# A change to a kernel

A Trainium2 kernel in Tile. Each change is traced through the code before it is run; then its result is given, and at the end why.

## The inputs

From the reference program:

~~~python
D_MODEL = 1024
BATCH = 1
SEQ = 512
DEPTH = 1
D_MIX = D_MODEL
D_A = D_MIX // 2
D_B = D_MIX - D_A
HEAD_DIM = 64
H_A = D_A // HEAD_DIM
H_B = D_B // HEAD_DIM
N_KV = 2
GQA = H_B // N_KV
D_KV = N_KV * HEAD_DIM
CHUNK = 128
CMP_BLOCK = 32
CMP_STRIDE = 16
CMP_HIDDEN = 256
SEL_BLOCK = 64
N_SELECT = 16
WINDOW = 512
Q_BLOCK = 128
N_GATES = 3
D_IN = 2 * D_A + D_B + 6 * D_KV + N_GATES * H_B
D_FF = int(math.ceil(8 * D_MODEL / 3 / 256)) * 256
EPS = 1e-6
NEG = -1e30
FORCE = 1e4
kernel_name = "hybrid_gmlp_nsa_parallel_heads"
_first_inputs = setup_inputs
_narrow_inputs = setup_inputs
~~~

The reference program's inputs, by name, type and shape:

~~~text
x: float32 [1, 512, 1024]
norm_mix_w: float32 [1, 1024]
w_in: float32 [1, 1024, 2328]
gmlp_norm_w: float32 [1, 512]
gmlp_ws: float32 [1, 8, 128, 128]
gmlp_bs: float32 [1, 8, 128]
cmp_pos_k: float32 [1, 32, 64]
cmp_pos_v: float32 [1, 32, 64]
cmp_k_w1: float32 [1, 2048, 256]
cmp_k_w2: float32 [1, 256, 64]
cmp_v_w1: float32 [1, 2048, 256]
cmp_v_w2: float32 [1, 256, 64]
gate_b: float32 [1, 24]
out_norm_a_w: float32 [1, 512]
out_norm_b_w: float32 [1, 512]
w_o: float32 [1, 1024, 1024]
norm_ffn_w: float32 [1, 1024]
w_gate: float32 [1, 1024, 2816]
w_up: float32 [1, 1024, 2816]
w_down: float32 [1, 2816, 1024]
final_norm_w: float32 [1024]
~~~

## The kernel

This version passes the check below. Lines that stand in the diff are not repeated here, as marked.

~~~python
from contextlib import ExitStack
import concourse.bass as bass
import concourse.tile as tile
from concourse import mybir
from concourse.masks import make_identity
from concourse._compat import with_exitstack
F32 = mybir.dt.float32
F32R = mybir.dt.float32r
AF = mybir.ActivationFunctionType
OP = mybir.AluOpType
AX = mybir.AxisListType
PSUM = bass.MemoryType.PSUM
EPS = 1e-6
NEG = -8e30
BIG = 3e38
P = 128
S = 512
NT = S // P
DM = 1024
KD = DM // P
DA = 512
HD = 64
NH = 8
NKV = 2
NCMP = 31
DFF = 2816
NFB = DFF // P
# ... lines 28 to 33 stand in the diff
    tc: tile.TileContext,
    x, norm_mix_w, w_in, gmlp_norm_w, gmlp_ws, gmlp_bs,
    cmp_pos_k, cmp_pos_v, cmp_k_w1, cmp_k_w2, cmp_v_w1, cmp_v_w2,
    gate_b, out_norm_a_w, out_norm_b_w, w_o, norm_ffn_w,
    w_gate, w_up, w_down, final_norm_w,
    out,
):
    nc = tc.nc
# ... lines 42 to 57 stand in the diff
        nc.vector.tensor_tensor(out=o, in0=a, in1=hi.bitcast(F32), op=OP.subtract)
    def copy_a(o, a):
# ... lines 60 to 77 stand in the diff
        nc.tensor.matmul(ps, lhsT=sl, rhs=mh, start=False, stop=last)
    def bcast_row(vec, n, name, tag=None):
# ... lines 80 to 98 stand in the diff
    nc.vector.memset(ones, 1.0)
    mhalf = cp.tile([P, 1], F32, name="mhalf")
    nc.vector.memset(mhalf, -0.5)
    maskw = cp.tile([P, S], F32, name="maskw")
    nc.gpsimd.memset(maskw, 0.0)
    nc.gpsimd.affine_select(out=maskw[:, S - P:], in_=maskw[:, S - P:], compare_op=OP.is_ge, fill=NEG,
                            base=0, pattern=[[-1, P]], channel_multiplier=1)
    cmask = cp.tile([P, NT, 32], F32, name="cmask")
    nc.gpsimd.memset(cmask, 0.0)
    nc.gpsimd.affine_select(out=cmask, in_=cmask, compare_op=OP.is_ge, fill=NEG,
                            base=-31, pattern=[[P, NT], [-16, 32]], channel_multiplier=1)
    valid = cp.tile([P, 1], F32, name="valid")
    nc.gpsimd.memset(valid, 1.0)
    nc.gpsimd.affine_select(out=valid, in_=valid, compare_op=OP.is_ge, fill=0.0,
                            base=-31, pattern=[[0, 1]], channel_multiplier=1)
# ... lines 114 to 169 stand in the diff
            for par in range(2):
                base = z[rows, par:par + 1]
# ... lines 172 to 230 stand in the diff
                nc.tensor.matmul(kc, lhsT=w2_sb[:, c], rhs=hid[:, c].rearrange("p (h n) -> p h n", h=NKV),
                                 start=(c == 0), stop=(c == 1))
            for par in range(2):
                A = KC[:, :, par, par * HD:par * HD + NCMP]
                B = KC[:, :, par, par * HD + 32:par * HD + 32 + NCMP]
                copy_a(A[0:HD], kc)
                copy_a(B[HD:P], kc)
                sub(A[HD:P], kc, A[0:HD])
                sub(B[0:HD], kc, A[0:HD])
        else:
            vc = cps[:NCMP, :, 0:HD]
            for h in range(NKV):
                for c in range(2):
                    nc.tensor.matmul(vc[:, h], lhsT=hid[:, c, h * NCMP:(h + 1) * NCMP], rhs=w2_sb[:, c],
# ... lines 245 to 250 stand in the diff
    nc.gpsimd.memset(gw.bitcast(F32), 0.0)
# ... lines 252 to 358 stand in the diff
        nc.vector.tensor_reduce(out=mx, in_=s, op=OP.max, axis=AX.X)
        nc.vector.tensor_tensor(out=s, in0=s, in1=mx.unsqueeze(2).to_broadcast([P, NH, 32]), op=OP.subtract)
        nc.scalar.activation(s, s, AF.Exp, scale=0.125)
        sm = small([P, NH], f"smc{i}", "smc")
        nc.vector.tensor_reduce(out=sm, in_=s, op=OP.add, axis=AX.X)
        nc.vector.reciprocal(sm, sm)
        if i == 0:
# ... lines 366 to 414 stand in the diff
                PT = t4([P, 2, S], F32R, f"PT_{name}")
                copy_a(PT[:rows, 0], ptf)
# ... lines 417 to 532 stand in the diff
        "gate_b", "out_norm_a_w", "out_norm_b_w", "w_o", "norm_ffn_w",
        "w_gate", "w_up", "w_down", "final_norm_w"]
_OUTS = [((1, 512, 1024), "float32")]
def kernel(**inputs):
    import numpy as _np
    import concourse.bacc as _bacc
    import concourse.tile as _tile
    from concourse import mybir as _mybir
    from concourse.bass_utils import run_bass_kernel_spmd as _run
    nc = _bacc.Bacc("TRN2", target_bir_lowering=False, num_devices=1)
    arrays, args = {}, []
    for name in _INS:
        a = _np.ascontiguousarray(inputs[name])
        arrays[f"in_{name}_dram"] = a
        args.append(nc.dram_tensor(f"in_{name}_dram", a.shape, _mybir.dt.from_np(a.dtype), kind="ExternalInput").ap())
    for i, (shape, dtype) in enumerate(_OUTS):
        dt = _mybir.dt.from_np(_np.dtype(dtype))
        args.append(nc.dram_tensor(f"out_{i}_dram", shape, dt, kind="ExternalOutput").ap())
    with _tile.TileContext(nc) as tc:
        hybrid_gmlp_nsa_kernel(tc, *args)
    r = _run(nc, [arrays], core_ids=[0])
    return r.results[0]["out_0_dram"]
~~~

## The check

Each version is built for the chip and then run in the instruction-level simulator with its race detector on. The run must end, and the outputs must be finite and agree with the reference within bounds. A version can fail by a data race, a semaphore race, a deadlock, NaN or inf, wrong values, a read of memory that it has not written, or a refusal by the build. The simulator fills memory that was never written with NaN and refuses most reads of bytes that still belong to an earlier tile. Tile gives a tile its slot at its first write; tiles of one tag take their slots in the order in which the code first writes them, while other ready work may be reordered; a deadlock over slots is found when the kernel is built. The race detector takes semaphore waits and drains, with what follows from them, as order. Queue order serves between TensorE's matmuls and transposes, except in the row-tile case below; on another engine it does not order a compute instruction's write after an earlier compute instruction's read, whatever the distance. It also counts as data races, when nothing orders them, two engines on one PSUM bank and 32-partition quadrant, reads included; two matmuls from different row tiles of one tiling mode into one bank and quadrant; and two Pool instructions in which different Q7 cores both read or both write the same 16 partitions, the cores being counted from each operand's start partition. A wait on an engine's compute instruction covers its earlier compute instructions. Most reads of SBUF or PSUM bytes last written under another tensor's name are refused, padding included.

## Change 1, to the kernel above

~~~diff
--- before.py
+++ after.py
@@ -28,6 +28,7 @@
 C_U, C_V, C_Q, C_KC, C_KS, C_KW, C_G = 0, 512, 1024, 1536, 1792, 2048, 2304
 NG = 24
 FFN_GROUPS = (12, 10)
+NBIG, NP, NRAW, NSPL, T4, T2 = 11, 3, 3, 4, 3, 5
 @with_exitstack
 def hybrid_gmlp_nsa_kernel(
     ctx: ExitStack,
@@ -42,16 +43,16 @@
     x, out = x[0], out[0]
     w_in, w_o, w_gate, w_up, w_down = w_in[0], w_o[0], w_gate[0], w_up[0], w_down[0]
     cp = ctx.enter_context(tc.tile_pool(name="consts", bufs=1))
-    bp = ctx.enter_context(tc.tile_pool(name="big", bufs=7))
+    bp = ctx.enter_context(tc.tile_pool(name="big", bufs=NBIG))
     wp = ctx.enter_context(tc.tile_pool(name="weights", bufs=2))
     tp = ctx.enter_context(tc.tile_pool(name="temps", bufs=3))
     sp = ctx.enter_context(tc.tile_pool(name="small", bufs=4))
-    def big(shape, dt, name):
-        return bp.tile(shape, dt, tag="big", name=name)
+    def b8(shape, dt, name):
+        return bp.tile(shape, dt, tag="b8", name=name)
     def t4(shape, dt, name):
-        return tp.tile(shape, dt, tag="t4", name=name, bufs=3)
+        return tp.tile(shape, dt, tag="t4", name=name, bufs=T4)
     def t2(shape, dt, name):
-        return tp.tile(shape, dt, tag="t2", name=name, bufs=4)
+        return tp.tile(shape, dt, tag="t2", name=name, bufs=T2)
     def small(shape, name, tag, bufs=4):
         return sp.tile(shape, F32, name=name, tag=tag, bufs=bufs)
     def sub(o, a, hi):
@@ -60,18 +61,18 @@
         nc.scalar.activation(o, a, AF.Copy)
     def scale_p(o, a, s):
         nc.gpsimd.tensor_scalar(out=o, in0=a, scalar1=s, scalar2=1.0, op0=OP.mult, op1=OP.mult)
-    def load_unit(parts, shape, name):
-        raw = wp.tile([P, *shape], F32, tag="wr", name=f"{name}_r")
-        for dst, src in parts:
-            nc.sync.dma_start(dst(raw), src)
-        hi = wp.tile([P, *shape], F32R, tag="wh", name=f"{name}_h")
-        lo = wp.tile([P, *shape], F32R, tag="wl", name=f"{name}_l")
-        copy_a(hi, raw)
-        sub(lo, raw, hi)
-        return hi, lo
+    def load_raw(src, shape, name):
+        raw = wp.tile([P, *shape], F32, tag="wr", name=f"{name}_r", bufs=NRAW)
+        nc.sync.dma_start(raw, src)
+        return raw
+    def split(raw, shape, name):
+        w = wp.tile([P, 2, *shape], F32R, tag="ws", name=f"{name}_s", bufs=NSPL)
+        copy_a(w[:, 0], raw)
+        sub(w[:, 1], raw, w[:, 0])
+        return w[:, 0], w[:, 1]
     def load_cols(w, r0, nk, c0, n, name):
         src = w[r0:r0 + nk * P, c0:c0 + n].rearrange("(k p) f -> p k f", p=P)
-        return load_unit([(lambda r: r, src)], [nk, n], name)
+        return split(load_raw(src, [nk, n], name), [nk, n], name)
     def mm3(ps, sh, sl, mh, ml, first, last):
         nc.tensor.matmul(ps, lhsT=sh, rhs=mh, start=first, stop=False)
         nc.tensor.matmul(ps, lhsT=sh, rhs=ml, start=False, stop=False)
@@ -80,19 +81,24 @@
         t = cp.tile([P, DM if tag else n], F32, name=name, tag=tag or name)[:, :n]
         nc.sync.dma_start(t, bass.AP(tensor=vec.tensor, offset=vec.offset, ap=[[0, P], [1, n]]))
         return t
-    x_sb = big([P, NT, DM], F32, "x_sb")
-    for t in range(NT):
-        nc.sync.dma_start(x_sb[:, t], x[t * P:(t + 1) * P])
+    x_sb = [b8([P, 2, DM], F32, f"x_sb{t}") for t in range(2)]
+    def xt(t):
+        return x_sb[t // 2][:, t % 2]
     wrow = t4([1, DM], F32, "wrow")
     nc.scalar.dma_start(wrow, norm_mix_w)
-    u_kcvc = load_cols(w_in, 0, KD, C_KC, 256, "w_kcvc")
+    wv_raw = []
+    for t in range(NT):
+        nc.sync.dma_start(xt(t), x[t * P:(t + 1) * P])
+        if t < NRAW:
+            wv_raw.append(load_raw(w_in[t * 256:(t + 1) * 256, C_V:C_V + 512].rearrange("(k p) f -> p k f", p=P),
+                                   [2, 512], f"wv{t}"))
     vec = cp.tile([80, P], F32, name="vec")
-    nc.scalar.dma_start(vec[0:4], out_norm_a_w[0].rearrange("(k p) -> k p", p=P))
-    nc.scalar.dma_start(vec[4:8], out_norm_b_w[0].rearrange("(k p) -> k p", p=P))
-    nc.scalar.dma_start(vec[8:16], gmlp_bs[0])
+    nc.gpsimd.dma_start(vec[0:4], out_norm_a_w[0].rearrange("(k p) -> k p", p=P))
+    nc.gpsimd.dma_start(vec[4:8], out_norm_b_w[0].rearrange("(k p) -> k p", p=P))
+    nc.gpsimd.dma_start(vec[8:16], gmlp_bs[0])
     for r0, pos in ((16, cmp_pos_k), (48, cmp_pos_v)):
         for c in range(2):
-            nc.scalar.dma_start(vec[r0:r0 + 32, c * HD:(c + 1) * HD], pos[0])
+            nc.gpsimd.dma_start(vec[r0:r0 + 32, c * HD:(c + 1) * HD], pos[0])
     ident = cp.tile([P, P], F32, name="ident")
     make_identity(nc, ident)
     ones = cp.tile([1, P], F32, name="ones")
@@ -114,56 +120,86 @@
     def rstd_of(ssq, n, name):
         ms = small([P, 1], f"ms_{name}", "ms", 8)
         nc.vector.tensor_scalar(out=ms, in0=ssq, scalar1=1.0 / n, scalar2=EPS, op0=OP.mult, op1=OP.add)
-        r = sp.tile([P, 1], F32, name=f"rstd_{name}", tag="rstd", bufs=8)
+        r = small([P, 1], f"rstd_{name}", "rstd", 8)
         nc.gpsimd.tensor_tensor(out=r, in0=ms, in1=mhalf, op=OP.pow)
         return r
     def square_sum(src, junk, name):
-        acc = sp.tile([P, 1], F32, name=f"ssq_{name}", tag="ssq", bufs=8)
+        acc = small([P, 1], f"ssq_{name}", "ssq", 8)
         nc.scalar.activation(junk, src, AF.Square, accum_out=acc)
         return acc
-    def norm_transpose(pool, tag, bufs, x_t, ssq, wb, dst_h, dst_l, t, name):
+    def norm_transpose(x_t, ssq, wb, xs, dst_h, dst_l, t, name):
         r = rstd_of(ssq, DM, name)
-        xs = t4([P, DM], F32, f"xs_{name}")
         for hf in range(2):
             c = slice(hf * 512, hf * 512 + 512)
-            nc.vector.scalar_tensor_tensor(out=xs[:, c], in0=x_t[:, c], scalar=r, in1=wb[hf],
+            nc.vector.scalar_tensor_tensor(out=xs[:, c], in0=x_t[:, c], scalar=r, in1=wb[:, c],
                                            op0=OP.mult, op1=OP.mult)
-            pt = pool.tile([P, 4, P], F32, tag=tag, name=f"pt_{name}_{hf}", bufs=bufs)
+            pt = bank("T", [P, 4, P], f"pt_{name}_{hf}")
             for k in range(4):
                 nc.tensor.transpose(pt[:, k], xs[:, (hf * 4 + k) * P:(hf * 4 + k + 1) * P], ident)
-            d = (slice(None), slice(hf * 4, hf * 4 + 4), slice(t * P, (t + 1) * P))
-            copy_a(dst_h[d], pt)
-            sub(dst_l[d], pt, dst_h[d])
+            d = (slice(None), slice(None), slice(t * P, (t + 1) * P))
+            copy_a(dst_h[hf][d], pt)
+            sub(dst_l[hf][d], pt, dst_h[hf][d])
     zp = tc.tile_pool(name="ps_z", bufs=1, space=PSUM, reuse_waits="tile")
     ps = zp.__enter__()
-    def bank(tag, bufs, shape, name):
-        return ps.tile(shape, F32, tag=tag, name=name, bufs=bufs)
-    wps = [bank("M", 5, [P, 512], f"wps{h}") for h in range(2)]
+    NB = {"M": 2, "S": 2, "T": 3, "O": 1, "G": 4, "D": 4}
+    def bank(tag, shape, name):
+        return ps.tile(shape, F32, tag=tag, name=name, bufs=NB[tag])
+    wbn = cp.tile([P, DM], F32, name="wbn", tag="wb")
     for h in range(2):
-        nc.tensor.matmul(wps[h], lhsT=ones, rhs=wrow[:, h * 512:h * 512 + 512], start=True, stop=True)
-    hT_h = big([P, KD, S], F32R, "hT_h")
-    hT_l = big([P, KD, S], F32R, "hT_l")
-    for t in range(NT):
-        junk = t4([P, DM], F32, f"junk{t}")
-        ssq = square_sum(x_sb[:, t], junk, f"x{t}")
-        norm_transpose(ps, "T", 3, x_sb[:, t], ssq, wps, hT_h, hT_l, t, f"x{t}")
-    vps = bank("T", 3, [P, 512], "vps")
+        wps = bank("S", [P, 512], f"wps{h}")
+        nc.tensor.matmul(wps, lhsT=ones, rhs=wrow[:, h * 512:h * 512 + 512], start=True, stop=True)
+        copy_a(wbn[:, h * 512:h * 512 + 512], wps)
+    hTh = [b8([P, 4, S], F32R, f"hTh{a}") for a in range(2)]
+    hTl = [b8([P, 4, S], F32R, f"hTl{a}") for a in range(2)]
+    for t in range(NT):
+        xs = t4([P, DM], F32, f"xs{t}")
+        ssq = square_sum(xt(t), xs, f"x{t}")
+        norm_transpose(xt(t), ssq, wbn, xs, hTh, hTl, t, f"x{t}")
+    def tokmajor(c0, name, tags, raws=()):
+        zs = [bank(tags[t], [P, 512], f"z_{name}{t}") for t in range(NT)]
+        units = []
+        for g in range(4):
+            if g < len(raws):
+                units.append(split(raws[g], [2, 512], f"w{name}{g}"))
+            else:
+                units.append(load_cols(w_in, g * 256, 2, c0, 512, f"w{name}{g}"))
+        for t in range(NT):
+            ts = slice(t * P, (t + 1) * P)
+            for g, (hi, lo) in enumerate(units):
+                for k in range(2):
+                    kk = g * 2 + k
+                    mm3(zs[t], hTh[kk // 4][:, kk % 4, ts], hTl[kk // 4][:, kk % 4, ts], hi[:, k], lo[:, k],
+                        kk == 0, kk == KD - 1)
+        return zs
+    vnh = b8([P, NT, DA], F32R, "vnh")
+    vnl = b8([P, NT, DA], F32R, "vnl")
+    zs = tokmajor(C_V, "v", "MMSS", wv_raw)
+    gwb = bcast_row(gmlp_norm_w, DA, "gwb", tag="wb2")
+    for t, z in enumerate(zs):
+        gv = t2([P, DA], F32, f"gv{t}")
+        nc.scalar.activation(gv, z, AF.Gelu_apprx_tanh)
+        vf = t2([P, DA], F32, f"vf{t}")
+        ssq = square_sum(gv, vf, f"v{t}")
+        r = rstd_of(ssq, DA, f"v{t}")
+        nc.vector.scalar_tensor_tensor(out=vf, in0=gv, scalar=r, in1=gwb, op0=OP.mult, op1=OP.mult)
+        copy_a(vnh[:, t], vf)
+        sub(vnl[:, t], vf, vnh[:, t])
+    vps = bank("T", [P, 512], "vps")
     nc.tensor.transpose(vps[:, :80], vec, ident[:80, :80])
     vecT = cp.tile([P, 80], F32, name="vecT")
     copy_a(vecT, vps[:, :80])
     w_a, w_b, bsT = vecT[:, 0:4], vecT[:, 4:8], vecT[:, 8:16]
     pos = {"k": vecT[:, 16:48], "v": vecT[:, 48:80]}
-    def fblock(unit, c0, name):
-        hi, lo = unit
-        z = bank("M", 5, [P, S], f"z_{name}")
+    def fblock(c0, name):
+        hi, lo = load_cols(w_in, 0, KD, c0, P, f"w_{name}")
+        z = bank("M", [P, S], f"z_{name}")
         for k in range(KD):
-            mm3(z, hi[:, k, c0:c0 + P], lo[:, k, c0:c0 + P], hT_h[:, k], hT_l[:, k], k == 0, k == KD - 1)
+            mm3(z, hi[:, k], lo[:, k], hTh[k // 4][:, k % 4], hTl[k // 4][:, k % 4], k == 0, k == KD - 1)
         return z
     NX = NKV * NCMP
-    X2b = big([P, 2, 16, 2, NX], F32R, "X2")
     X2 = {}
-    for kv_i, nm in enumerate(("k", "v")):
-        z = fblock(u_kcvc, kv_i * P, f"c{nm}")
+    def blocks(nm, c0):
+        z = fblock(c0, f"c{nm}")
         xf = t4([P, 16, NKV, NCMP], F32, f"xf_{nm}")
         for h in range(NKV):
             rows = slice(h * HD, (h + 1) * HD)
@@ -172,59 +208,43 @@
                 src = bass.AP(tensor=base.tensor, offset=base.offset, ap=[base.ap[0], [2, 16], [16, NCMP]])
                 pv = pos[nm][rows, par::2].unsqueeze(2).to_broadcast([HD, 16, NCMP])
                 nc.vector.tensor_tensor(out=xf[par * HD:(par + 1) * HD, :, h, :], in0=src, in1=pv, op=OP.add)
-        X2[nm] = X2b[:, kv_i]
+        X2[nm] = b8([P, 16, 2, NX], F32R, f"X2_{nm}")
         xff = xf.rearrange("p c h n -> p c (h n)")
         copy_a(X2[nm][:, :, 0, :], xff)
         sub(X2[nm][:, :, 1, :], xff, X2[nm][:, :, 0, :])
-    KAB = big([P, NKV, 2, 2, S], F32R, "KAB")
-    Vt = cp.tile([P, 2, NT, NKV, P], F32R, name="Vt")
-    QS = big([P, NH, S], F32R, "QS")
-    def keys(br, z):
-        for kv in range(NKV):
-            rows = slice(kv * HD, (kv + 1) * HD)
-            A, B = KAB[:, kv, 0, br], KAB[:, kv, 1, br]
-            copy_a(A[0:HD], z[rows])
-            copy_a(B[HD:P], z[rows])
-            hi = A[0:HD] if kv == 0 else B[HD:P]
-            sub(A[HD:P], z[rows], hi)
-            sub(B[0:HD], z[rows], hi)
-    def values(br, z):
-        vT = t2([P, S], F32, f"vT{br}")
-        copy_a(vT, z)
-        pt = bank("T", 3, [P, NT * NKV, HD], f"ptv{br}")
-        for j in range(NT):
-            nc.tensor.transpose(pt[:, 2 * j:2 * j + 2, :], vT[:, j * P:(j + 1) * P], ident)
-        v = Vt[:, br].rearrange("p j k c -> p (j k) c")
-        copy_a(v[:, :, 0:HD], pt)
-        sub(v[:, :, HD:P], pt, v[:, :, 0:HD])
-    for br, c0 in ((0, C_KS), (1, C_KW)):
-        u = load_cols(w_in, 0, KD, c0, 256, f"w_kv{br}")
-        keys(br, fblock(u, 0, f"k{br}"))
-        values(br, fblock(u, P, f"v{br}"))
     sel = cp.tile([2 * NX, NX], F32, name="sel")
     nc.vector.tensor_tensor(out=sel, in0=ident[:2 * NX, 0:NX], in1=ident[:2 * NX, NX:2 * NX], op=OP.add)
     KC = cp.tile([P, NKV, 2, P], F32R, name="KC")
     VC = cp.tile([32, NKV, P], F32R, name="VC")
     nc.gpsimd.memset(KC.bitcast(F32), 0.0)
     nc.gpsimd.memset(VC.bitcast(F32), 0.0)
-    for nm, w1, w2 in (("k", cmp_k_w1, cmp_k_w2), ("v", cmp_v_w1, cmp_v_w2)):
-        w2_sb = cp.tile([P, 2, HD], F32, name=f"w2_{nm}")
-        nc.sync.dma_start(w2_sb, w2[0].rearrange("(k p) d -> p k d", p=P))
-        pre = bank("M", 5, [P, 512], f"pre_{nm}")
-        for g in range(2):
-            hi, lo = load_cols(w1[0], g * 1024, 8, 0, 256, f"w1{nm}{g}")
-            for c in range(8):
-                lhs = X2[nm][:, g * 8 + c].rearrange("p a n -> p (a n)")
-                nc.tensor.matmul(pre[:2 * NX, :256], lhsT=lhs, rhs=hi[:, c], start=(g == 0 and c == 0), stop=False)
-                nc.tensor.matmul(pre[:2 * NX, :256], lhsT=lhs, rhs=lo[:, c], start=False, stop=(g == 1 and c == 7))
+    W1 = {"k": cmp_k_w1, "v": cmp_v_w1}
+    W2 = {"k": cmp_k_w2, "v": cmp_v_w2}
+    PRE, W2S = {}, {}
+    def compress_part(nm, g):
+        if g == 0:
+            PRE[nm] = bank("O", [P, 512], f"pre_{nm}")
+            W2S[nm] = cp.tile([P, 2, HD], F32, name=f"w2_{nm}")
+            nc.sync.dma_start(W2S[nm], W2[nm][0].rearrange("(k p) d -> p k d", p=P))
+        raw = load_raw(W1[nm][0, g * 512:(g + 1) * 512].rearrange("(c p) f -> p c f", p=P), [4, 256], f"w1{nm}{g}")
+        w = wp.tile([P, 4, 2, 256], F32R, tag="ws", name=f"w1{nm}{g}_s", bufs=NSPL)
+        copy_a(w[:, :, 0], raw)
+        sub(w[:, :, 1], raw, w[:, :, 0])
+        for c in range(4):
+            cc = g * 4 + c
+            nc.tensor.matmul(PRE[nm][:2 * NX], lhsT=X2[nm][:, cc].rearrange("p a n -> p (a n)"),
+                             rhs=w[:, c].rearrange("p a f -> p (a f)"), start=(cc == 0), stop=(cc == 15))
+    def compress_end(nm):
+        pre, w2_sb = PRE[nm], W2S[nm]
         pre_sb = t2([P, 256], F32, f"pre_sb_{nm}")
         copy_a(pre_sb[:2 * NX], pre[:2 * NX, :256])
-        hps = bank("M", 5, [P, 2, NX], f"hps_{nm}")
+        nc.vector.tensor_tensor(out=pre_sb[:2 * NX], in0=pre[:2 * NX, 256:], in1=pre_sb[:2 * NX], op=OP.add)
+        hps = bank("T", [P, 2, NX], f"hps_{nm}")
         for c in range(2):
             nc.tensor.matmul(hps[:, c], lhsT=pre_sb[:2 * NX, c * P:(c + 1) * P], rhs=sel, start=True, stop=True)
         hid = t2([P, 2, NX], F32, f"hid_{nm}")
         nc.scalar.activation(hid, hps, AF.Gelu_apprx_tanh)
-        cps = bank("M", 5, [P, NKV, NCMP + 33], f"cps_{nm}")
+        cps = bank("T", [P, NKV, NCMP + 33], f"cps_{nm}")
         if nm == "k":
             kc = cps[:HD, :, 0:NCMP]
             for c in range(2):
@@ -245,6 +265,47 @@
                                      start=(c == 0), stop=(c == 1))
             copy_a(VC[:NCMP, :, 0:HD], vc)
             sub(VC[:NCMP, :, HD:P], vc, VC[:NCMP, :, 0:HD])
+    KAB = [b8([P, 2, 2, S], F32R, f"KAB{kv}") for kv in range(NKV)]
+    Vt = b8([P, 2, NT, NKV, P], F32R, "Vt")
+    QS = [b8([P, 4, S], F32R, f"QS{kv}") for kv in range(NKV)]
+    def keys(br, z):
+        for kv in range(NKV):
+            rows = slice(kv * HD, (kv + 1) * HD)
+            A, B = KAB[kv][:, 0, br], KAB[kv][:, 1, br]
+            copy_a(A[0:HD], z[rows])
+            copy_a(B[HD:P], z[rows])
+            hi = A[0:HD] if kv == 0 else B[HD:P]
+            sub(A[HD:P], z[rows], hi)
+            sub(B[0:HD], z[rows], hi)
+    def values(br, z):
+        vT = t2([P, S], F32, f"vT{br}")
+        copy_a(vT, z)
+        pt = bank("T", [P, NT * NKV, HD], f"ptv{br}")
+        for j in range(NT):
+            nc.tensor.transpose(pt[:, 2 * j:2 * j + 2, :], vT[:, j * P:(j + 1) * P], ident)
+        v = Vt[:, br].rearrange("p j k c -> p (j k) c")
+        copy_a(v[:, :, 0:HD], pt)
+        sub(v[:, :, HD:P], pt, v[:, :, 0:HD])
+    def queries(b):
+        z = fblock(C_Q + b * P, f"q{b}")
+        Q, e = QS[b // 2], 2 * (b % 2)
+        copy_a(Q[0:HD, e], z[0:HD])
+        copy_a(Q[HD:P, e + 1], z[HD:P])
+        sub(Q[HD:P, e], z[0:HD], Q[0:HD, e])
+        sub(Q[0:HD, e + 1], z[HD:P], Q[HD:P, e + 1])
+    blocks("k", C_KC)
+    blocks("v", C_KC + P)
+    work = [lambda: keys(0, fblock(C_KS, "k0")), lambda: values(0, fblock(C_KS + P, "v0")),
+            lambda: queries(0), lambda: queries(1), lambda: queries(2), lambda: queries(3),
+            lambda: keys(1, fblock(C_KW, "k1")), lambda: values(1, fblock(C_KW + P, "v1"))]
+    for g in range(4):
+        work[g]()
+        compress_part("k", g)
+    compress_end("k")
+    for g in range(4):
+        work[4 + g]()
+        compress_part("v", g)
+    compress_end("v")
     g_raw = t2([P, KD, NG], F32, "g_raw")
     nc.sync.dma_start(g_raw, w_in[:, C_G:C_G + NG].rearrange("(k p) f -> p k f", p=P))
     gw = t4([P, KD, P], F32R, "gw")
@@ -252,107 +313,39 @@
     copy_a(gw[:, :, 0:NG], g_raw)
     sub(gw[:, :, 32:32 + NG], g_raw, gw[:, :, 0:NG])
     gb = bcast_row(gate_b, NG, "gb")
-    zg = bank("M", 5, [P, S], "zg")
+    zg = bank("M", [P, S], "zg")
     for k in range(KD):
-        nc.tensor.matmul(zg, lhsT=gw[:, k], rhs=hT_h[:, k], start=(k == 0), stop=False)
-        nc.tensor.matmul(zg, lhsT=gw[:, k], rhs=hT_l[:, k], start=False, stop=(k == KD - 1))
+        nc.tensor.matmul(zg, lhsT=gw[:, k], rhs=hTh[k // 4][:, k % 4], start=(k == 0), stop=False)
+        nc.tensor.matmul(zg, lhsT=gw[:, k], rhs=hTl[k // 4][:, k % 4], start=False, stop=(k == KD - 1))
     gT = t2([64, S], F32, "gT")
     copy_a(gT, zg[:64])
-    ptg = bank("T", 3, [P, NT, 64], "ptg")
+    ptg = bank("T", [P, NT, 64], "ptg")
     for t in range(NT):
         nc.tensor.transpose(ptg[:, t], gT[:, t * P:(t + 1) * P], ident[:64, :64])
     gates = cp.tile([P, NT, NG], F32, name="gates")
     gs = cp.tile([P, NT, NG], F32, name="gs")
     nc.vector.tensor_tensor(out=gs, in0=ptg[:, :, 0:NG], in1=gb.unsqueeze(1).to_broadcast([P, NT, NG]), op=OP.add)
     nc.vector.tensor_tensor(out=gs, in0=ptg[:, :, 32:32 + NG], in1=gs, op=OP.add)
-    for qu in range(2):
-        u = load_cols(w_in, 0, KD, C_Q + qu * 256, 256, f"w_q{qu}")
-        for b in range(2):
-            z = fblock(u, b * P, f"q{qu}{b}")
-            e = qu * 4 + b * 2
-            copy_a(QS[0:HD, e], z[0:HD])
-            copy_a(QS[HD:P, e + 1], z[HD:P])
-            sub(QS[HD:P, e], z[0:HD], QS[0:HD, e])
-            sub(QS[0:HD, e + 1], z[HD:P], QS[HD:P, e + 1])
-    ws = t4([P, NH, P], F32, "ws")
-    nc.sync.dma_start(ws, gmlp_ws[0].rearrange("h t s -> t h s"))
-    nc.gpsimd.affine_select(out=ws, in_=ws, compare_op=OP.is_ge, fill=0.0, base=0,
-                            pattern=[[0, NH], [-1, P]], channel_multiplier=1)
-    wsT = big([P, 2, NH, P], F32R, "wsT")
-    ua = big([P, NT, DA], F32, "ua")
-    for hf in range(2):
-        pt = bank("T", 3, [P, 4, P], f"ptws{hf}")
-        for k in range(4):
-            nc.tensor.transpose(pt[:, k], ws[:, hf * 4 + k], ident)
-        copy_a(wsT[:, 0, hf * 4:hf * 4 + 4], pt)
-        sub(wsT[:, 1, hf * 4:hf * 4 + 4], pt, wsT[:, 0, hf * 4:hf * 4 + 4])
-    gwb = bcast_row(gmlp_norm_w, DA, "gwb", tag="wb")
-    def tokmajor(c0, name):
-        zs = [bank("M", 5, [P, 512], f"z_{name}{t}") for t in range(NT)]
-        for g in range(2):
-            hi, lo = load_cols(w_in, g * 512, 4, c0, 512, f"w_{name}{g}")
-            for t in range(NT):
-                ts = slice(t * P, (t + 1) * P)
-                for k in range(4):
-                    kk = g * 4 + k
-                    mm3(zs[t], hT_h[:, kk, ts], hT_l[:, kk, ts], hi[:, k], lo[:, k], kk == 0, kk == KD - 1)
-        return zs
-    vn = big([P, 2, NT, DA], F32R, "vn")
-    for t, z in enumerate(tokmajor(C_V, "v")):
-        gv = t2([P, DA], F32, f"gv{t}")
-        nc.scalar.activation(gv, z, AF.Gelu_apprx_tanh)
-        vf = t2([P, DA], F32, f"vf{t}")
-        ssq = square_sum(gv, vf, f"v{t}")
-        r = rstd_of(ssq, DA, f"v{t}")
-        nc.vector.scalar_tensor_tensor(out=vf, in0=gv, scalar=r, in1=gwb, op0=OP.mult, op1=OP.mult)
-        copy_a(vn[:, 0, t], vf)
-        sub(vn[:, 1, t], vf, vn[:, 0, t])
-    for t, z in enumerate(tokmajor(C_U, "u")):
+    ua = b8([P, NT, DA], F32, "ua")
+    for t, z in enumerate(tokmajor(C_U, "u", "MMSS")):
         nc.scalar.activation(ua[:, t], z, AF.Gelu_apprx_tanh)
-    for h2 in range(NH // 2):
-        sv = bank("M", 5, [P, 2, NT, HD], f"sv{h2}")
-        for hh in range(2):
-            h = h2 * 2 + hh
-            c = slice(h * HD, (h + 1) * HD)
-            mm3(sv[:, hh], wsT[:, 0, h], wsT[:, 1, h], vn[:, 0, :, c], vn[:, 1, :, c], True, True)
-            nc.vector.scalar_tensor_tensor(out=ua[:, :, c], in0=sv[:, hh], scalar=bsT[:, h:h + 1],
-                                           in1=ua[:, :, c], op0=OP.add, op1=OP.mult)
     nc.scalar.activation(gs, gs, AF.Exp, scale=-1.0)
     nc.vector.tensor_scalar(out=gs, in0=gs, scalar1=1.0, scalar2=None, op0=OP.add)
     nc.vector.reciprocal(gates, gs)
-    mix_h = big([P, KD, S], F32R, "mix_h")
-    mix_l = big([P, KD, S], F32R, "mix_l")
-    for t in range(NT):
-        junk = t2([P, DA], F32, f"junka{t}")
-        ssq = square_sum(ua[:, t], junk, f"a{t}")
-        r = rstd_of(ssq, DA, f"a{t}")
-        nc.vector.tensor_scalar(out=ua[:, t], in0=ua[:, t], scalar1=r, scalar2=None, op0=OP.mult)
-    for k in range(4):
-        pt = bank("T", 3, [P, NT, P], f"pta{k}")
-        for t in range(NT):
-            nc.tensor.transpose(pt[:, t], ua[:, t, k * P:(k + 1) * P], ident)
-        pf = pt.rearrange("p t c -> p (t c)")
-        nc.scalar.activation(mix_h[:, k], pf, AF.Copy, scale=w_a[:, k:k + 1])
-        nc.vector.scalar_tensor_tensor(out=mix_l[:, k], in0=pf, scalar=w_a[:, k:k + 1],
-                                       in1=mix_h[:, k].bitcast(F32), op0=OP.mult, op1=OP.subtract)
-    zp.__exit__(None, None, None)
-    ap_ = tc.tile_pool(name="ps_a", bufs=1, space=PSUM, reuse_waits="tile")
-    ps = ap_.__enter__()
     STs = []
     for p in range(4):
-        st = bank("M", 2, [P, S], f"st{p}")
+        st = bank("M", [P, S], f"st{p}")
         kv = p // 2
-        nc.tensor.matmul(st, lhsT=KC[:, kv, 0], rhs=QS[:, 2 * p], start=True, stop=False)
-        nc.tensor.matmul(st, lhsT=KC[:, kv, 1], rhs=QS[:, 2 * p + 1], start=False, stop=True)
-        st_sb = t2([P, S], F32, f"st_sb{p}")
+        nc.tensor.matmul(st, lhsT=KC[:, kv, 0], rhs=QS[kv][:, 2 * (p % 2)], start=True, stop=False)
+        nc.tensor.matmul(st, lhsT=KC[:, kv, 1], rhs=QS[kv][:, 2 * (p % 2) + 1], start=False, stop=True)
+        st_sb = tp.tile([P, S], F32, tag="st", name=f"st_sb{p}", bufs=4)
         copy_a(st_sb, st)
         STs.append(st_sb)
-    PC = []
-    for i in range(NT):
-        pt = bank("T", 2, [P, NH, 2, 32], f"ptc{i}")
+    def cmp_probs(i):
+        pt = bank("T", [P, NH, 2, 32], f"ptc{i}")
         for p in range(4):
             nc.tensor.transpose(pt[:, 2 * p:2 * p + 2], STs[p][:, i * P:(i + 1) * P], ident)
-        s = cp.tile([P, NH, 32], F32, name=f"sc{i}")
+        s = sp.tile([P, NH, 32], F32, tag="sc", name=f"sc{i}", bufs=2)
         nc.vector.tensor_tensor(out=s, in0=pt[:, :, 0], in1=cmask[:, i].unsqueeze(1).to_broadcast([P, NH, 32]), op=OP.add)
         nc.vector.tensor_tensor(out=s, in0=pt[:, :, 1], in1=s, op=OP.add)
         mx = small([P, NH], f"mxc{i}", "mxc")
@@ -366,49 +359,26 @@
             nc.vector.tensor_scalar(out=sm, in0=sm, scalar1=valid, scalar2=None, op0=OP.mult)
         nc.vector.tensor_tensor(out=sm, in0=sm, in1=gates[:, i, 0:NH], op=OP.mult)
         nc.vector.tensor_tensor(out=s, in0=s, in1=sm.unsqueeze(2).to_broadcast([P, NH, 32]), op=OP.mult)
-        PC.append(s)
+        return s
+    mixah = b8([P, 4, S], F32R, "mixah")
+    mixal = b8([P, 4, S], F32R, "mixal")
+    mixbh = b8([P, 4, S], F32R, "mixbh")
+    mixbl = b8([P, 4, S], F32R, "mixbl")
     rstd_b = [None] * NT
     for i in range(NT):
         n = (i + 1) * P
+        pc = cmp_probs(i)
         oraw = t2([P, 4, P], F32, f"oraw{i}")
         for kv in range(NKV):
             g = f"{i}_{kv}"
-            Pt = big([P, 4, 2, S], F32, f"P_{g}")
-            nm = small([P, 4, 2], f"nm_{g}", "nm")
-            sm = small([P, 4, 2], f"sm_{g}", "sm")
-            for hh in range(4):
-                h = kv * 4 + hh
-                q = QS[:, h, i * P:(i + 1) * P]
-                if i < 2:
-                    sb = bank("S", 3, [P, 2, n], f"s_{g}_{hh}")
-                    for a in range(2):
-                        nc.tensor.matmul(sb, lhsT=q, rhs=KAB[:, kv, a, :, :n], start=(a == 0), stop=(a == 1))
-                    sbr = [sb[:, 0], sb[:, 1]]
-                else:
-                    sbr = []
-                    for br in range(2):
-                        sb = bank("S", 3, [P, n], f"s_{g}_{hh}{br}")
-                        for a in range(2):
-                            nc.tensor.matmul(sb, lhsT=q, rhs=KAB[:, kv, a, br, :n], start=(a == 0), stop=(a == 1))
-                        sbr.append(sb)
-                for br in range(2):
-                    pr = Pt[:, hh, br, :n]
-                    nc.vector.tensor_tensor_reduce(out=pr, in0=sbr[br], in1=maskw[:, S - n:], scale=-0.125, scalar=BIG,
-                                                   op0=OP.add, op1=OP.min, accum_out=nm[:, hh, br:br + 1])
-                    nc.scalar.activation(pr, pr, AF.Exp, bias=nm[:, hh, br:br + 1], scale=-1.0,
-                                         accum_out=sm[:, hh, br:br + 1])
-            nc.vector.reciprocal(sm, sm)
-            nc.vector.tensor_tensor(out=sm, in0=sm,
-                                    in1=gates[:, i, NH:3 * NH].rearrange("p (b h) -> p h b", b=2)[:, kv * 4:kv * 4 + 4],
-                                    op=OP.mult)
-            for hh in range(4):
-                for br in range(2):
-                    pr = Pt[:, hh, br, :n]
-                    scale_p(pr, pr, sm[:, hh, br:br + 1])
-            o = bank("O", 1, [P, 4, P], f"o_{g}")
+            o = bank("O", [P, 4, P], f"o_{g}")
             of = o.rearrange("p h c -> p (h c)")
+            def softmax(sb, pr, nm, sm):
+                nc.vector.tensor_tensor_reduce(out=pr, in0=sb, in1=maskw[:, S - n:], scale=-0.125, scalar=BIG,
+                                               op0=OP.add, op1=OP.min, accum_out=nm)
+                nc.scalar.activation(pr, pr, AF.Exp, bias=nm, scale=-1.0, accum_out=sm)
             def pv(src, rows, v, first, last, name):
-                pt = bank("T", 2, [P, 4, P], f"ptp_{name}")
+                pt = bank("T", [P, 4, P], f"ptp_{name}")
                 for hh in range(4):
                     nc.tensor.transpose(pt[:rows, hh], src(hh), ident)
                 ptf = pt.rearrange("p h c -> p (h c)")[:rows]
@@ -417,116 +387,164 @@
                 sub(PT[:rows, 1], ptf, PT[:rows, 0])
                 for a in range(2):
                     nc.tensor.matmul(of, lhsT=v, rhs=PT[:rows, a], start=(first and a == 0), stop=(last and a == 1))
-            pv(lambda hh: PC[i][:, kv * 4 + hh], 32, VC[:, kv], True, False, f"{g}_c")
-            for j in range(i + 1):
-                for br in range(2):
-                    pv(lambda hh: Pt[:, hh, br, j * P:(j + 1) * P], P, Vt[:, br, j, kv], False,
-                       j == i and br == 1, f"{g}_{j}{br}")
+            nbr = 2 if i < 2 else 1
+            for b0 in range(0, 2, nbr):
+                Pt = bp.tile([P, 4, nbr, n], F32, tag="P", name=f"P_{g}_{b0}", bufs=NP)
+                nm = small([P, 4, nbr], f"nm_{g}_{b0}", "nm")
+                sm = small([P, 4, nbr], f"sm_{g}_{b0}", "sm")
+                for hh in range(4):
+                    q = QS[kv][:, hh, i * P:(i + 1) * P]
+                    sb = bank("S", [P, nbr, n], f"s_{g}_{hh}{b0}")
+                    for a in range(2):
+                        nc.tensor.matmul(sb, lhsT=q, rhs=KAB[kv][:, a, b0:b0 + nbr, :n], start=(a == 0), stop=(a == 1))
+                    for br in range(nbr):
+                        softmax(sb[:, br], Pt[:, hh, br], nm[:, hh, br:br + 1], sm[:, hh, br:br + 1])
+                nc.vector.reciprocal(sm, sm)
+                gt = gates[:, i, NH:3 * NH].rearrange("p (b h) -> p h b", b=2)[:, kv * 4:kv * 4 + 4, b0:b0 + nbr]
+                nc.vector.tensor_tensor(out=sm, in0=sm, in1=gt, op=OP.mult)
+                for hh in range(4):
+                    for br in range(nbr):
+                        scale_p(Pt[:, hh, br], Pt[:, hh, br], sm[:, hh, br:br + 1])
+                for j in range(i + 1):
+                    for br in range(nbr):
+                        pv(lambda hh: Pt[:, hh, br, j * P:(j + 1) * P], P, Vt[:, b0 + br, j, kv],
+                           b0 + br == 0 and j == 0, False, f"{g}_{j}{b0 + br}")
+            pv(lambda hh: pc[:, kv * 4 + hh], 32, VC[:, kv], False, True, f"{g}_c")
             ol = t2([HD, 4, P], F32, f"ol_{g}")
             copy_a(ol, o[HD:P])
             for par in range(2):
                 nc.vector.tensor_tensor(out=oraw[par * HD:(par + 1) * HD, 2 * kv:2 * kv + 2],
                                         in0=o[0:HD, par::2], in1=ol[:, par::2], op=OP.add)
-        pt = bank("T", 2, [P, 4, P], f"pto{i}")
+        pt = bank("T", [P, 4, P], f"pto{i}")
         for k in range(4):
             nc.tensor.transpose(pt[:, k], oraw[:, k], ident)
         junk = t2([P, 4, P], F32, f"junko{i}")
         ssq = square_sum(pt, junk, f"o{i}")
         rstd_b[i] = rstd_of(ssq, DA, f"o{i}")
-        d = (slice(None), slice(4, 8), slice(i * P, (i + 1) * P))
+        d = (slice(None), slice(None), slice(i * P, (i + 1) * P))
         nc.vector.tensor_tensor(out=oraw, in0=oraw, in1=w_b.unsqueeze(2).to_broadcast([P, 4, P]), op=OP.mult)
-        copy_a(mix_h[d], oraw)
-        sub(mix_l[d], oraw, mix_h[d])
-    x2 = big([P, NT, DM], F32, "x2")
-    for t in range(NT):
-        nc.sync.dma_start(x2[:, t], x[t * P:(t + 1) * P])
-    for part in range(2):
-        us = [load_unit([(lambda r: r, w_o[part * 512 + g * 256:part * 512 + (g + 1) * 256].rearrange("(k p) f -> p k f", p=P))],
-                        [2, DM], f"wo{part}{g}") for g in range(2)]
+        copy_a(mixbh[d], oraw)
+        sub(mixbl[d], oraw, mixbh[d])
+    ws = t4([P, NH, P], F32, "ws")
+    nc.sync.dma_start(ws, gmlp_ws[0].rearrange("h t s -> t h s"))
+    nc.gpsimd.affine_select(out=ws, in_=ws, compare_op=OP.is_ge, fill=0.0, base=0,
+                            pattern=[[0, NH], [-1, P]], channel_multiplier=1)
+    wsT = b8([P, 2, NH, P], F32R, "wsT")
+    for hf in range(2):
+        pt = bank("M", [P, 4, P], f"ptws{hf}")
+        for k in range(4):
+            nc.tensor.transpose(pt[:, k], ws[:, hf * 4 + k], ident)
+        copy_a(wsT[:, 0, hf * 4:hf * 4 + 4], pt)
+        sub(wsT[:, 1, hf * 4:hf * 4 + 4], pt, wsT[:, 0, hf * 4:hf * 4 + 4])
+    for h2 in range(NH // 2):
+        sv = bank("M", [P, 2, NT, HD], f"sv{h2}")
+        for hh in range(2):
+            h = h2 * 2 + hh
+            c = slice(h * HD, (h + 1) * HD)
+            mm3(sv[:, hh], wsT[:, 0, h], wsT[:, 1, h], vnh[:, :, c], vnl[:, :, c], True, True)
+            nc.vector.scalar_tensor_tensor(out=ua[:, :, c], in0=sv[:, hh], scalar=bsT[:, h:h + 1],
+                                           in1=ua[:, :, c], op0=OP.add, op1=OP.mult)
+    for t in range(NT):
+        junk = t2([P, DA], F32, f"junka{t}")
+        ssq = square_sum(ua[:, t], junk, f"a{t}")
+        r = rstd_of(ssq, DA, f"a{t}")
+        nc.vector.tensor_scalar(out=ua[:, t], in0=ua[:, t], scalar1=r, scalar2=None, op0=OP.mult)
+    for k in range(4):
+        pt = bank("M", [P, NT, P], f"pta{k}")
+        for t in range(NT):
+            nc.tensor.transpose(pt[:, t], ua[:, t, k * P:(k + 1) * P], ident)
+        pf = pt.rearrange("p t c -> p (t c)")
+        nc.scalar.activation(mixah[:, k], pf, AF.Copy, scale=w_a[:, k:k + 1])
+        nc.vector.scalar_tensor_tensor(out=mixal[:, k], in0=pf, scalar=w_a[:, k:k + 1],
+                                       in1=mixah[:, k].bitcast(F32), op0=OP.mult, op1=OP.subtract)
+    x2p = [b8([P, 2, DM], F32, f"x2_{a}") for a in range(2)]
+    x2 = [x2p[t // 2][:, t % 2] for t in range(NT)]
+    for t in range(NT):
+        nc.sync.dma_start(x2[t], x[t * P:(t + 1) * P])
+    for part, (mh, ml) in enumerate(((mixah, mixal), (mixbh, mixbl))):
+        us = [[load_cols(w_o, part * 512 + g * 256, 2, hf * 512, 512, f"wo{part}{hf}{g}") for g in range(2)] for hf in range(2)]
         for t in range(NT):
             ts = slice(t * P, (t + 1) * P)
             for hf in range(2):
                 c = slice(hf * 512, hf * 512 + 512)
-                po = bank("M", 2, [P, 512], f"po{part}{t}{hf}")
+                po = bank("M", [P, 512], f"po{part}{t}{hf}")
                 for k in range(4):
-                    kk = part * 4 + k
-                    hi, lo = us[k // 2]
-                    mm3(po, mix_h[:, kk, ts], mix_l[:, kk, ts], hi[:, k % 2, c], lo[:, k % 2, c], k == 0, k == 3)
+                    hi, lo = us[hf][k // 2]
+                    mm3(po, mh[:, k, ts], ml[:, k, ts], hi[:, k % 2], lo[:, k % 2], k == 0, k == 3)
                 if part == 0:
-                    nc.vector.tensor_tensor(out=x2[:, t, c], in0=po, in1=x2[:, t, c], op=OP.add)
+                    nc.vector.tensor_tensor(out=x2[t][:, c], in0=po, in1=x2[t][:, c], op=OP.add)
                 else:
-                    nc.vector.scalar_tensor_tensor(out=x2[:, t, c], in0=po, scalar=rstd_b[t], in1=x2[:, t, c],
+                    nc.vector.scalar_tensor_tensor(out=x2[t][:, c], in0=po, scalar=rstd_b[t], in1=x2[t][:, c],
                                                    op0=OP.mult, op1=OP.add)
     fwb = bcast_row(norm_ffn_w, DM, "fwb", tag="wb")
-    h2_h = big([P, KD, S], F32R, "h2_h")
-    h2_l = big([P, KD, S], F32R, "h2_l")
-    def two_squares(t, name):
-        s2 = sp.tile([P, 2], F32, name=f"s2_{name}", tag="s2", bufs=4)
+    h2h = [b8([P, 4, S], F32R, f"h2h{a}") for a in range(2)]
+    h2l = [b8([P, 4, S], F32R, f"h2l{a}") for a in range(2)]
+    def two_squares(t, junk, name):
+        s2 = small([P, 2], f"s2_{name}", "s2")
         for hf in range(2):
-            junk = t2([P, 512], F32, f"junk_{name}{hf}")
-            nc.scalar.activation(junk, x2[:, t, hf * 512:hf * 512 + 512], AF.Square, accum_out=s2[:, hf:hf + 1])
-        ssq = sp.tile([P, 1], F32, name=f"ssq_{name}", tag="ssq", bufs=8)
+            c = slice(hf * 512, hf * 512 + 512)
+            nc.scalar.activation(junk[:, c], x2[t][:, c], AF.Square, accum_out=s2[:, hf:hf + 1])
+        ssq = small([P, 1], f"ssq_{name}", "ssq", 8)
         nc.vector.tensor_tensor(out=ssq, in0=s2[:, 0:1], in1=s2[:, 1:2], op=OP.add)
         return ssq
     for t in range(NT):
-        ssq = two_squares(t, f"f{t}")
-        norm_transpose(ps, "T", 2, x2[:, t], ssq, [fwb[:, 0:512], fwb[:, 512:]], h2_h, h2_l, t, f"f{t}")
-    ap_.__exit__(None, None, None)
+        xs = t4([P, DM], F32, f"xf{t}")
+        ssq = two_squares(t, xs, f"f{t}")
+        norm_transpose(x2[t], ssq, fwb, xs, h2h, h2l, t, f"f{t}")
+    zp.__exit__(None, None, None)
     fp = tc.tile_pool(name="ps_f", bufs=1, space=PSUM, reuse_waits="tile")
     ps = fp.__enter__()
     f0 = 0
     onw = None
     for gi, nb in enumerate(FFN_GROUPS):
+        last_group = gi == len(FFN_GROUPS) - 1
         acts = []
         for b in range(nb):
             f = f0 + b
-            srcs = [(lambda r, a=a: r[:, :, a, :], w[:, f * P:(f + 1) * P].rearrange("(k p) c -> p k c", p=P))
-                    for a, w in ((0, w_gate), (1, w_up))]
-            hi, lo = load_unit(srcs, [KD, 2, P], f"wgu{f}")
             pg = []
-            for a in range(2):
-                z = bank("G", 4, [P, S], f"gu{f}{a}")
+            for a, w in ((0, w_gate), (1, w_up)):
+                hi, lo = load_cols(w, 0, KD, f * P, P, f"w{'gu'[a]}{f}")
+                z = bank("G", [P, S], f"gu{f}{a}")
                 for k in range(KD):
-                    mm3(z, hi[:, k, a], lo[:, k, a], h2_h[:, k], h2_l[:, k], k == 0, k == KD - 1)
+                    mm3(z, hi[:, k], lo[:, k], h2h[k // 4][:, k % 4], h2l[k // 4][:, k % 4], k == 0, k == KD - 1)
                 pg.append(z)
             sg = t2([P, S], F32, f"sg{f}")
             nc.scalar.activation(sg, pg[0], AF.Silu)
             nc.vector.tensor_tensor(out=sg, in0=pg[1], in1=sg, op=OP.mult)
-            if b % 4 == 0:
-                acts.append(big([P, 4, 2, S], F32R, f"act{f}"))
-            at = acts[-1][:, b % 4]
+            if b % 2 == 0:
+                acts.append(b8([P, 2, 2, S], F32R, f"act{f}"))
+            at = acts[-1][:, b % 2]
             copy_a(at[:, 0], sg)
             sub(at[:, 1], sg, at[:, 0])
-        if gi == len(FFN_GROUPS) - 1:
+        if last_group:
             onw = bcast_row(final_norm_w, DM, "onw", tag="wb")
-        last_group = gi == len(FFN_GROUPS) - 1
         for hf in range(2):
             c = slice(hf * 512, hf * 512 + 512)
-            pd = [bank("D", 4, [P, 512], f"pd{gi}{hf}{t}") for t in range(NT)]
-            units = []
-            b = 0
-            while b < nb:
-                n = min(4, nb - b)
-                units.append((b, n, load_cols(w_down, (f0 + b) * P, n, hf * 512, 512, f"wd{gi}{hf}{b}")))
-                b += n
-            for ui, (b0, n, (hi, lo)) in enumerate(units):
+            pd = [bank("D", [P, 512], f"pd{gi}{hf}{t}") for t in range(NT)]
+            units = [load_cols(w_down, (f0 + b) * P, 2, hf * 512, 512, f"wd{gi}{hf}{b}") for b in range(0, nb, 2)]
+            tail = NSPL if last_group and hf == 1 else 1
+            chunks = [[u] for u in range(len(units) - tail)] + [list(range(len(units) - tail, len(units)))]
+            for us in chunks:
                 for t in range(NT):
                     ts = slice(t * P, (t + 1) * P)
-                    for k in range(n):
-                        b = b0 + k
-                        at = acts[b // 4][:, b % 4]
-                        mm3(pd[t], at[:, 0, ts], at[:, 1, ts], hi[:, k], lo[:, k], b == 0, b == nb - 1)
+                    for u in us:
+                        hi, lo = units[u]
+                        for k in range(2):
+                            b = 2 * u + k
+                            at = acts[u][:, k]
+                            mm3(pd[t], at[:, 0, ts], at[:, 1, ts], hi[:, k], lo[:, k], b == 0, b == nb - 1)
             for t in range(NT):
-                nc.vector.tensor_tensor(out=x2[:, t, c], in0=pd[t], in1=x2[:, t, c], op=OP.add)
+                nc.vector.tensor_tensor(out=x2[t][:, c], in0=pd[t], in1=x2[t][:, c], op=OP.add)
         f0 += nb
     for t in range(NT):
-        ssq = two_squares(t, f"y{t}")
+        junk = t4([P, DM], F32, f"junky{t}")
+        ssq = two_squares(t, junk, f"y{t}")
         r = rstd_of(ssq, DM, f"y{t}")
         for hf in range(2):
             c = slice(hf * 512, hf * 512 + 512)
-            nc.vector.scalar_tensor_tensor(out=x2[:, t, c], in0=x2[:, t, c], scalar=r, in1=onw[:, c],
+            nc.vector.scalar_tensor_tensor(out=x2[t][:, c], in0=x2[t][:, c], scalar=r, in1=onw[:, c],
                                            op0=OP.mult, op1=OP.mult)
-            nc.sync.dma_start(out[t * P:(t + 1) * P, c], x2[:, t, c])
+            nc.sync.dma_start(out[t * P:(t + 1) * P, c], x2[t][:, c])
     fp.__exit__(None, None, None)
 _INS = ["x", "norm_mix_w", "w_in", "gmlp_norm_w", "gmlp_ws", "gmlp_bs",
         "cmp_pos_k", "cmp_pos_v", "cmp_k_w1", "cmp_k_w2", "cmp_v_w1", "cmp_v_w2",
~~~

### Trace

1. The diff in order, without judgement.
 - Constants: `NBIG, NP, NRAW, NSPL, T4, T2 = 11, 3, 3, 4, 3, 5`.
 - Pools: tag `big` (7 slots) becomes `b8` (`NBIG` slots); `t2` goes from 4 to 5. Tags `wh`/`wl` become one tag `ws`, and `wr` gets 3 slots.
 - Prologue: `x_sb` becomes two tiles, `wv` weights are preloaded, and the `vec` loads move to the gpsimd queue.
 - PSUM: one pool with `M` 2, `S` 2, `T` 3, `O` 1, then the FFN pool with `G` 4 and `D` 4.
 - `hT`, `KAB`, `QS`, `X2`, `vn`, `mix`, `x2` and `h2` are split into smaller `b8` tiles; `Vt` moves into `b8`.
 - Compression is cut into quarters, interleaved with `work[...]`.
 - Attention: `P` tiles get their own tag, `sc` gets 2 slots, and `st` gets 4.
 - The gMLP tail moves after attention; `w_o` is loaded by column halves.
 - FFN: gate and up load separately, `acts` tiles hold two blocks, and down-projection chunks are regrouped.

2. PSUM space. 2 + 2 + 3 + 1 = 8 banks in `ps_z`, and 4 + 4 = 8 in `ps_f`. Each tile is at most 512 fp32, that is 2 KiB; `s_…` at i = 1 is [2, 256] and `pre_…` is 512 columns. The 8 banks of the PSUM page are filled exactly.

3. SBUF, per partition in bytes.
 - After: `b8` 11 × 8192 = 90112; `P` 3 × 8192 = 24576; `wr` 3 × 4096 = 12288; `ws` 4 × 8192 = 32768; `t4` 12288; `t2` 10240; `st` 8192. Constants with two 4096-byte row tags come to about 17888, and small tiles with `sc` to about 3456. The sum is about 211808.
 - Before: 7 × 16384 = 114688; three weight tags × 2 × 8192 = 49152; `t4` 12288; `t2` 8192; constants about 26080 (`Vt` 8192 and four `sc` tiles in them, one row tag fewer); small about 1408. The sum is again about 211808.
 - The Trainium skill's SBUF page gives about 208 KiB usable, 212992 bytes. The total is unchanged from a version that built, so space closes; one more `b8` slot would not fit.

4. Does `b8` run dry during projection? First writes go in the order `x_sb0`, `x_sb1`, `hTh0`, `hTl0`, `hTh1`, `hTl1`, `vnh`, `vnl`, `X2_k`, `X2_v`, `KAB0`: 11. `KAB1` and `Vt` take the `x_sb` slots, whose last readers are in `norm_transpose`. `QS0`, written in `queries(0)`, finds all 11 live and must take `X2_k`, whose last reader is `compress_part("k", 3)`, later in the code. Is that a cycle? Those matmuls need `ws` tiles and the `O` bank only. `z_q0` and `z_q1` sit in the two `M` banks, and their weights are freed by their own matmuls. The compress work can go ahead, so `X2_k` is freed and `QS0` proceeds.

5. The second half is tighter. `QS1` waits for `X2_v`, released by `compress_part("v", 3)`. `z_q2` and `z_q3` hold both `M` banks, so the `C_KW` and `C_KW + P` blocks cannot run, and their splits stay in `ws`. The `ws` order is `w_q2, w1v0, w_q3, w1v1, w_k1, w1v2, w_v1, w1v3`. With `w_k1` and `w_v1` held, `w1v2` and `w1v3` have the other two of 4 slots. `X2_v` is released and the chain continues. `NSPL` = 4 closes this.

6. `ua`. Live then: four `hT`, two `vn`, two `KAB`, `Vt`, two `QS` = 11. `ua` waits for an `hT` slot. The matmuls of `tokmajor(C_U, …)` write four distinct banks `MMSS` and need no `ua`, so they finish and free four slots. No cycle.

7. Attention to `h2`. `ua`, `mixbh` and `mixbl` take three of those four slots, and `wsT` the last. `mixah` and `mixal` can take slots of `KAB`, `Vt`, `QS` or `vn`, all released by then without them. `x2_0` and `x2_1` follow. `h2h` and `h2l` are four more, and the remaining `mix` tiles are released by the output projection. Nothing blocks here.

8. FFN, first group. `FFN_GROUPS = (12, 10)`, so nb = 12. `if b % 2 == 0: acts.append(b8([P, 2, 2, S], F32R, f"act{f}"))` fires at b = 0, 2, 4, 6, 8, 10, which makes 6 tiles. What else is live in `b8`?
 - `x2_0` and `x2_1`: read until the final normalisation and the `out` DMA, so 2.
 - `h2h[0..1]` and `h2l[0..1]`: read by `mm3(z, hi[:, k], lo[:, k], h2h[k // 4]…)` in both groups, so 4.
 The total is 2 + 4 + 6 = 12 against `NBIG` = 11. After b = 9 the tiles are 2 + 4 + 5 = 11, all full. `act10` has no free slot at its first write, `copy_a(at[:, 0], sg)`.

9. Can one of the eleven be freed before `act10` is written?
 - `act0` … `act8` are read in the down projection for hf = 0 and again for hf = 1. The hf = 0 tiles `pd` take all four `D` banks. Each accumulates to `b == nb - 1`, that is b = 11, which reads `acts[5]`, namely `act10`. Until then `nc.vector.tensor_tensor(out=x2[t][:, c], in0=pd[t], …)` cannot evacuate, the hf = 1 `pd` tiles get no `D` bank, and the hf = 1 reads of `act0` cannot happen. So no act tile is released.
 - `h2` needs the second group's gate and up matmuls to finish. These may run ahead, but each block ends in a `sg` tile of `t2` that waits for its act tile. `sg10` … `sg14` fill the 5 `t2` slots, and `gu15` and `gu16` then fill the four `G` banks. Blocks up to f = 21 remain, so `h2` stays live.
 - `x2` needs the evacuations of both groups.
 Every release depends on `act10`, and `act10` depends on a release: a closed cycle.

10. Was the old count also over? The old tiles were 16 KiB with 7 slots: `x2` 1, `h2_h` and `h2_l` 2, `acts` 12 / 4 = 3, total 6. The old version had a spare; splitting the tiles gives 12 halves against 11 slots. The disagreement is real.

11. Remaining places, briefly. `pv` of `{g}_0{0}` opens the `O` accumulation with `b0 + br == 0 and j == 0`, and the `_c` call closes it, so each group has one start and one stop. The compression matmul makes 512 columns, hi and lo side by side; `compress_end` adds the halves with one PSUM input and one SBUF input. In the second group, acts would need 5 tiles: 2 + 4 + 5 = 11, which fits. Only the first group overflows.

12. Weighing. The space total equals that of the passing version, and the projection waits in steps 4 to 6 resolve. The shortage at `act10` holds on every schedule, and a slot deadlock is found when the kernel is built, ahead of any simulated access. The forecast is a deadlock over tag `b8` in the first FFN group.

Verdict before the run: it deadlocks (chance of passing: 3 in 100).

### Result

The version deadlocked.

~~~text
DeadlockException: Deadlock detected!
Tile act10_3332 (needed by I-3333, InstActivation from kernel.py::61) is waiting for a slot of tag 'b8' of pool 'big' (bufs=11); all of that tag's slots are held by act0_2677, act2_2808, act4_2939, act6_3070, act8_3201, h2h0_2502, h2h1_2503, h2l0_2504, h2l1_2505, x2_0_2230, x2_1_2231.
Tile pd010_3582 (needed by I-3616, InstMatmult from kernel.py::77) is waiting for a slot of tag 'D' of pool 'ps_f' (bufs=4); all of that tag's slots are held by pd000_3400, pd001_3401, pd002_3402, pd003_3403.
Tile wd016_s_3603 (needed by I-3604, InstActivation from kernel.py::61) is waiting for a slot of tag 'ws' of pool 'weights' (bufs=4); all of that tag's slots are held by wd0010_s_3431, wd010_s_3588, wd012_s_3593, wd014_s_3598.
Tile wg12_r_3764 (needed by I-3765, InstDMACopy from kernel.py::66) is waiting for a slot of tag 'wr' of pool 'weights' (bufs=3); all of that tag's slots are held by wd0110_r_3611, wd016_r_3601, wd018_r_3606.
If the tiles on a line above must be live at the same time, raise bufs= for their tag or give some of them another tag.
  line 569, in kernel: with _tile.TileContext(nc) as tc:
~~~

## Trying a fix

Steps 8 and 9 found this fault: `act10_3332` waits on `b8` (bufs=11), held by five `act`, four `h2` and two `x2` tiles. The lines for `D`, `ws` and `wr` follow from it. The sixth tile needs a slot elsewhere; tag `P` is idle after attention.

~~~diff
--- before.py
+++ after.py
@@ -513,5 +513,8 @@
             nc.vector.tensor_tensor(out=sg, in0=pg[1], in1=sg, op=OP.mult)
             if b % 2 == 0:
-                acts.append(b8([P, 2, 2, S], F32R, f"act{f}"))
+                if b // 2 < NBIG - 6:
+                    acts.append(b8([P, 2, 2, S], F32R, f"act{f}"))
+                else:
+                    acts.append(bp.tile([P, 2, 2, S], F32R, tag="P", name=f"act{f}", bufs=NP))
             at = acts[-1][:, b % 2]
             copy_a(at[:, 0], sg)
~~~

Six live tiles leave five `b8` slots for activations, so only `act10` moves. It takes 8192 bytes, the size of a `P` slot, and the total stays near 211808. With it written, the `pd` banks empty, the second column half runs, and the second group's five tiles reuse `b8`. The last chunk needs exactly four `ws` slots. The main risk is a race or a space refusal that the deadlock hid. Chance of passing: 80 in 100.

The patched version passed the check.

The run confirms that one idle `P` slot for `act10` removes the deadlock, within the space that SBUF has. The patch cures the fault. With it, `act10` waits for the last use of the attention tile that held its `P` slot. The patched version was not run on a chip. It keeps the whole change, but leaves no spare slot: `b8` still has all 11 slots in use in both FFN groups, so `act12` must wait until the first group releases a tile. No other place needs mending.

## Why change 1 failed

The deciding rule, from the message and the code, is that tiles which must be live together need as many slots as there are tiles, when none can be released before the last is written. Before the change each tile was twice as large and half as many were needed, 1 + 2 + 3 = 6 in 7 slots, so one slot was spare.

On a chip. The build stops while the instructions are being ordered, so no program exists and nothing reaches a chip.

The trace in hindsight. The forecast of a deadlock was right, and steps 8 and 9 decided it.

One side argument in step 9 is false: "`sg10` … `sg14` fill the 5 `t2` slots, and `gu15` and `gu16` then fill the four `G` banks". Gate and up work stops after f = 11, because `wg12_r` waits for a `wr` slot, so `sg12` and later are never written. The conclusion that `h2` stays live still holds, by way of the weight slots.

The failing run settles that the `QS0`, `QS1` and `ua` waits of steps 4 to 6 resolve, since the build got past them. The pass of the patched version settles that the space of step 3 suffices and that the second group's 11 tiles in 11 slots, counted in step 11, do fit.

To carry over. When large tiles are split into smaller ones under a new slot count, recount the tiles live together in each phase, such as accumulated activations plus operands kept for a later group, and follow what releases each. Equal total bytes do not show that the slots suffice.
